# A change to a kernel

A Trainium2 kernel in Tile. Each change is traced through the code before it is run; then its result is given, and at the end why.

## The inputs

From the reference program:

~~~python
D_MODEL = 2048
BATCH = 1
SEQ = 256
DEPTH = 1
N_MIXERS = 4
MEM_LEN = 256
RMS_EPS = 1e-6
NEG = -1e30
BIG = 1e30
SSD_EXPAND = 2
SSD_D_INNER = SSD_EXPAND * D_MODEL
SSD_HEAD_DIM = 64
SSD_N_HEADS = SSD_D_INNER // SSD_HEAD_DIM
SSD_N_GROUPS = 8
SSD_HPG = SSD_N_HEADS // SSD_N_GROUPS
SSD_D_STATE = 128
SSD_CONV = 4
SSD_CHUNK = 128
SSD_CONV_DIM = SSD_D_INNER + 2 * SSD_N_GROUPS * SSD_D_STATE
SSD_IN_DIM = SSD_D_INNER + SSD_CONV_DIM + SSD_N_HEADS
NSA_HEAD_DIM = 128
NSA_N_HEADS = D_MODEL // NSA_HEAD_DIM
NSA_KV_GROUPS = 4
NSA_HPG = NSA_N_HEADS // NSA_KV_GROUPS
NSA_KV_DIM = NSA_KV_GROUPS * NSA_HEAD_DIM
NSA_CMP_BLOCK = 32
NSA_CMP_STRIDE = 16
NSA_CMP_HIDDEN = 256
NSA_SLC_BLOCK = 64
NSA_TOPK = 16
NSA_N_LOCAL = 2
NSA_WINDOW = 512
NSA_Q_BLOCK = 64
NSA_WIN_Q_BLOCK = 128
NSA_IN_DIM = NSA_N_HEADS * NSA_HEAD_DIM + 6 * NSA_KV_DIM + 3 * NSA_N_HEADS
SGU_CHUNK = 128
SGU_WIDTH = 2 * D_MODEL
SGU_GROUPS = 8
SGU_GROUP_DIM = SGU_WIDTH // SGU_GROUPS
XA_HEADS = 4
~~~

The reference program's inputs, by name, type and shape:

~~~text
x: float32 [1, 256, 2048]
mem: float32 [1, 256, 2048]
norm_pre: float32 [1, 3, 2048]
norm_post: float32 [1, 3, 2048]
norm_mem: float32 [1, 2048]
ssd_w_in: float32 [1, 2048, 10304]
ssd_conv_w: float32 [1, 4, 6144]
ssd_conv_b: float32 [1, 6144]
ssd_dt_bias: float32 [1, 64]
ssd_a_log: float32 [1, 64]
ssd_d: float32 [1, 64]
ssd_norm_g: float32 [1, 4096]
ssd_w_out: float32 [1, 4096, 2048]
nsa_w_in: float32 [0, 2048, 5168]
nsa_cmp_pos: float32 [0, 2, 32, 128]
nsa_cmp_w1: float32 [0, 2, 4096, 256]
nsa_cmp_w2: float32 [0, 2, 256, 128]
nsa_w_out: float32 [0, 2048, 2048]
sgu_w_in: float32 [0, 2048, 8192]
sgu_b_in: float32 [0, 8192]
sgu_ln_g: float32 [0, 4096]
sgu_w_spatial: float32 [0, 8, 128, 128]
sgu_b_spatial: float32 [0, 8, 128]
sgu_w_out: float32 [0, 4096, 2048]
pool_w_in: float32 [0, 2048, 2048]
pool_w_group: float32 [0, 4, 512, 512]
pool_scale: float32 [0, 4, 512]
pool_w_out: float32 [0, 2048, 2048]
xa_w_q: float32 [1, 2048, 512]
xa_w_kv: float32 [1, 2048, 1024]
xa_w_o: float32 [1, 512, 2048]
ffn_w_up: float32 [1, 2048, 11264]
ffn_conv_w: float32 [1, 3, 11264]
ffn_conv_b: float32 [1, 11264]
ffn_w_down: float32 [1, 5632, 2048]
~~~

## The kernel

This version passes the check below. Parts that the changes do not touch are left out, as marked.

~~~python
from contextlib import ExitStack
import concourse.bass as bass
import concourse.tile as tile
from concourse import mybir
from concourse._compat import with_exitstack
F32 = mybir.dt.float32
FR = mybir.dt.float32r
I32 = mybir.dt.int32
AF = mybir.ActivationFunctionType
OP = mybir.AluOpType
T = 256
DM = 2048
KD = DM // 128
DI = 4096
NH = 64
# ... lines 16 to 22 left out
GS = 16
# ... lines 24 to 33 left out
        self.lanes, self.pe, self.early, self.late, self.tail, self.opener = [], {}, [], [], [], None
@with_exitstack
def hybrid_layer_kernel(ctx, tc, xT, memT, pvd, alog, w_dt, w_in, w_kv, w_q, w_out, w_o, w_up, w_dn, out):
    nc = tc.nc
    V, S, P, PE = nc.vector, nc.scalar, nc.gpsimd, nc.tensor
    consts = ctx.enter_context(tc.tile_pool(name="consts", bufs=1))
    rawp = ctx.enter_context(tc.tile_pool(name="raw", bufs=RAW_BUFS))
    splitp = ctx.enter_context(tc.tile_pool(name="split", bufs=SPLIT_BUFS))
    psum = ctx.enter_context(tc.tile_pool(name="psum", bufs=1, space=bass.MemoryType.PSUM))
# ... lines 43 to 45 left out
    H = consts.tile([128, KD, 2 * T], FR, name="H")
    G = consts.tile([128, GS, 2 * T], FR, name="G")
# ... lines 48 to 50 left out
    tri = consts.tile([128, 128], F32, name="tri")
    after = consts.tile([128, 128], F32, name="after")
# ... lines 53 to 56 left out
    def col(name, j):
        return pv[:, PV[name] + j:PV[name] + j + 1]
    chunks, hi_t, lo_t, raw_t = [], {}, {}, {}
    state = {"dma": 0, "hi": 0, "lo": 0, "limit": 0}
    def issue_dma(c):
        src, n = chunks[c][:2]
        raw_t[c] = rawp.tile([128, 2048], F32, name="raw")
# ... lines 64 to 70 left out
    def split_hi(c, h):
        kind = chunks[c][2]
        if kind == "dt":
            if h == 0:
                hi = splitp.tile([128, 1024], FR, name="hi")
                lo = splitp.tile([128, 1024], FR, name="lo")
# ... lines 77 to 82 left out
        hi_t[c, h] = splitp.tile([128, 1024], FR, name="hi")
        S.activation(hi_t[c, h][:, :b - a], raw_t[c][:, a:b], AF.Copy)
    def split_lo(c, h):
        kind = chunks[c][2]
# ... lines 87 to 94 left out
        lo_t[c, h] = splitp.tile([128, 1024], FR, name="lo")
# ... lines 96 to 116 left out
    bg = []
    def step(n=1):
        while bg and n:
            if next(bg[0], bg) is bg:
                bg.pop(0)
            else:
                n -= 1
# ... lines 124 to 131 left out
    slots = []
    def new_chunk(src, n, kind="w"):
        chunks.append((src, n, kind))
        return len(chunks) - 1
    def slot():
        slots.append(Slot())
        return len(slots) - 1
# ... lines 139 to 141 left out
    def add_block(src, n, mov, post, lane_of=None):
# ... lines 143 to 147 left out
        PE.matmul(ps, whi, xhi, start=start, stop=False)
        PE.matmul(ps, whi, xlo, start=False, stop=False)
        PE.matmul(ps, wlo, xhi, start=False, stop=stop)
    def hilo(dst, src, scale=None):
        hi, lo = dst
        if scale is None:
            S.activation(hi, src, AF.Copy)
            yield
            V.tensor_tensor(lo, src, hi.bitcast(F32), op=OP.subtract)
        else:
            S.activation(hi, src, AF.Copy, scale=scale)
            yield
            V.scalar_tensor_tensor(lo, src, scale, hi.bitcast(F32), op0=OP.mult, op1=OP.subtract)
    def now(g):
        for _ in g:
            pass
    def halves(t):
        return t[:, 0:T], t[:, T:2 * T]
    class Norm:
        def __init__(self, pool, dim, prior=None, keep=None, name="rb"):
            self.pool, self.dim, self.prior, self.keep, self.name, self.n = pool, dim, prior, keep, name, 0
        def add(self, sq, eng=None, last=False):
            if self.n == 0:
                self.accs = [sq]
            elif last:
                self.accs.append(sq)
# ... lines 174 to 179 stand in the diff
            for t in range(2):
                PE.matmul(self.pss[t][:, 0:1], sq[:, t * 128:(t + 1) * 128], ones, start=(self.n == 0), stop=last)
            self.n += 1
        def pe1(self):
            ps = psum.tile([128, 512], F32, name="ms", bufs=2)
            self.pss = [ps, ps[:, 1:]]
            for t in range(2):
                for i, a in enumerate(self.accs):
                    PE.matmul(ps[:, t:t + 1], a[:, t * 128:(t + 1) * 128], ones, start=(i == 0),
                              stop=(i == len(self.accs) - 1))
            self.root()
        def root(self):
            v = self.pool.tile([128, 2], F32, name="nv", bufs=2)
            r = self.keep if self.keep is not None else self.pool.tile([128, 2], F32, name="nr", bufs=2)
            for t in range(2):
                V.tensor_scalar(v[:, t:t + 1], self.pss[t][:, 0:1], 1.0 / self.dim, EPS if self.prior is None else None,
                                op0=OP.mult, **({"op1": OP.add} if self.prior is None else {}))
            if self.prior is not None:
                q = self.prior
                V.tensor_tensor(v, v, q, op=OP.mult)
                V.tensor_tensor(v, v, q, op=OP.mult)
                V.tensor_scalar(v, v, EPS, None, op0=OP.add)
            P.tensor_tensor(r, v, mhalf, op=OP.pow)
            if self.prior is not None:
                P.tensor_tensor(r, r, self.prior, op=OP.mult)
            self.r = r
        def pe2(self, copy=True):
            ps = psum.tile([128, 512], F32, name="ms", bufs=2)
            for t in range(2):
                PE.transpose(ps[:, t * 128:(t + 1) * 128], self.r[:, t:t + 1].to_broadcast([128, 128]), ident)
            self.wide = ps[:, :T]
            if copy:
                self.rbc = self.pool.tile([128, T], F32, name=self.name, bufs=1 if self.name != "rb" else 2)
                V.tensor_copy(self.rbc, ps[:, :T])
    nc.scalar.dma_start(pv, pvd)
    P.iota(jp, pattern=[[1, 128]], base=0, channel_multiplier=-1)
    V.memset(ones, 1.0)
    V.memset(mhalf, -0.5)
    def make_consts():
        V.tensor_scalar(ident, jp, 0.0, None, op0=OP.is_equal)
        V.tensor_scalar(tri, jp, 0.0, None, op0=OP.is_ge)
        V.tensor_scalar(after, jp, 0.0, None, op0=OP.is_lt)
        V.tensor_tensor(fold, ident[:, 0:64], ident[:, 64:128], op=OP.add)
    phA = ExitStack()
    wA = phA.enter_context(tc.tile_pool(name="wA", bufs=1))
    B = {}
    movG = [G[:, k] for k in range(GS)]
    movH = [H[:, k] for k in range(KD)]
# ... lines 228 to 272 stand in the diff
        for t in range(2):
            PE.matmul(ps[:, t * NH:(t + 1) * NH], B["dtT"][:, t * 128:(t + 1) * 128], fold, start=True, stop=True)
        n = 2 * NH
        w = wA.tile([128, 768], F32, name="D", bufs=2)
        x, a, e, z, z2, p = (w[:, i * n:(i + 1) * n] for i in range(6))
        S.activation(x, ps[:, :n], AF.Copy)
        S.activation(nega, nega, AF.Exp)
        yield
        V.scalar_tensor_tensor(a, x, -1.0, x, op0=OP.mult, op1=OP.min)
        S.activation(e, a, AF.Exp)
        yield
        V.tensor_scalar(a, e, 2.0, None, op0=OP.add)
        V.reciprocal(p, a)
        yield
        V.tensor_tensor(z, e, p, op=OP.mult)
        V.tensor_tensor(z2, z, z, op=OP.mult)
        yield
        V.tensor_scalar(p, z2, 2.0 / 15, None, op0=OP.mult)
        for i in (13, 11, 9, 7, 5, 3):
            V.scalar_tensor_tensor(p, p, 2.0 / i, z2, op0=OP.add, op1=OP.mult)
        V.scalar_tensor_tensor(p, p, 2.0, z, op0=OP.add, op1=OP.mult)
        yield
        dt = dtt.rearrange("p a b -> p (a b)")
        V.scalar_tensor_tensor(dt, x, 0.0, p, op0=OP.max, op1=OP.add)
        B["a"] = a
        for t in range(2):
            V.scalar_tensor_tensor(a[:, t * NH:(t + 1) * NH], dtt[:, t], -1.0, nega, op0=OP.mult, op1=OP.mult)
    def dt3():
        a = B["a"]
        ps = psum.tile([128, 512], F32, name="ms", bufs=2)
        for t in range(2):
# ... lines 304 to 309 stand in the diff
        for t in range(2):
            PE.transpose(ps[0:64, t * 128:(t + 1) * 128], acs[:, t], ident)
        r = wA.tile([64, T], F32, name="rowt", bufs=1)
        S.activation(r, ps[0:64, :T], AF.Copy)
        nc.sync.dma_start(rows_d, r)
    ssd_norm = Norm(wA, DI, keep=ry)
    def conv(ps, blk, dst):
        u = wA.tile([128, T], F32, name="u", bufs=3)
        w = PV["cw"] + 4 * blk
        S.activation(u, ps[:, :T], AF.Identity, bias=col("cb", blk), scale=pv[:, w + 3:w + 4])
        yield
        for j in (2, 1, 0):
            d = 3 - j
            V.scalar_tensor_tensor(u[:, d:], ps[:, :T - d], pv[:, w + j:w + j + 1], u[:, d:],
                                   op0=OP.mult, op1=OP.add)
        S.activation(dst, u, AF.Silu)
    def bc_post(which, blk):
        def post(ps):
            t = wA.tile([128, T], F32, name="xsT", bufs=2)
            yield from conv(ps, blk, t)
            yield
            d = wA.tile([128, 2 * T], FR, name=which, bufs=1)
            yield from hilo(halves(d), t)
            B[which] = d
        return post
    def cb_mm(g):
        def fn():
            ps = psum.tile([128, 512], F32, name="ms", bufs=2)
            b, c = B["BT"], B["CT"]
# ... lines 339 to 348 stand in the diff
        def fn():
            r = wA.tile([128, 2, T], F32, name="rows", bufs=3)
            src = rows_d[2 * i:2 * i + 2]
            nc.sync.dma_start(r, bass.AP(tensor=src.tensor, offset=src.offset, ap=[[0, 128], [T, 2], [1, T]]))
            B["rows", i] = r
        return fn
    def decay(i):
        def fn():
            r = B.pop(("rows", i))
            d = wA.tile([128, 768], F32, name="D", bufs=2)
# ... lines 359 to 376 stand in the diff
            B["M", i] = (mh, ml)
        return fn
    def xs_post(i):
        def post(ps):
            t = wA.tile([128, T], F32, name="xsT", bufs=2)
            yield from conv(ps, i, t)
            B["xsT", i] = t
        return post
    def xs_tr(i):
        def fn():
            t = B["xsT", i]
            ps = psum.tile([128, 512], F32, name="pt", bufs=1)
            for j in range(2):
                PE.transpose(ps[:, j * 128:(j + 1) * 128], t[:, j * 128:(j + 1) * 128], ident)
            B["pt", i] = ps
        return fn
    def xdt(i):
        def fn():
            ps = B.pop(("pt", i))
            f = wA.tile([128, T], F32, name="xd", bufs=1)
            V.tensor_tensor(f.rearrange("p (a h c) -> p a h c", a=2, h=2),
                            ps[:, :T].rearrange("p (a h c) -> p a h c", a=2, h=2),
                            dtt[:, :, 2 * i:2 * i + 2, None].to_broadcast([128, 2, 2, 64]), op=OP.mult)
            d = wA.tile([128, 2 * T], FR, name="xdr", bufs=1)
            yield from hilo(halves(d), f)
            B["xd", i] = d
        return fn
    def y_mm(i):
        def fn():
            mh, ml = B.pop(("M", i))
            d = B.pop(("xd", i))
            ps = psum.tile([128, 512], F32, name="py", bufs=1)
            mm3(ps[:, :], d[:, 0:128], d[:, 256:384], mh[:, 0:512], ml[:, 0:512], True, False)
            mm3(ps[:, 256:512], d[:, 128:256], d[:, 384:512], mh[:, 512:768], ml[:, 512:768], False, True)
            B["y", i] = ps
        return fn
    def z_post(i):
        def post(ps):
            t = wA.tile([128, T], F32, name="sz", bufs=2)
            S.activation(t, ps[:, :T], AF.Silu)
            B["sz", i] = t
        return post
    def y_post(i):
        def fn():
            y = B.pop(("y", i)).rearrange("p (a h l) -> p a h l", a=2, h=2)
            x = B.pop(("xsT", i)).rearrange("p (a l) -> p a l", a=2)
            sz = B.pop(("sz", i))
            t = wA.tile([128, T], F32, name="yt", bufs=1)
            t3 = t.rearrange("p (a l) -> p a l", a=2)
            for h in range(2):
                q = slice(64 * h, 64 * h + 64)
                V.scalar_tensor_tensor(t3[q], x[q], pv[q, PV["dsk"] + i:PV["dsk"] + i + 1], y[q, :, h],
                                       op0=OP.mult, op1=OP.add)
# ... lines 430 to 437 stand in the diff
        if kind == "pe":
            x.pe.setdefault(k, []).append(fn)
        else:
            getattr(x, kind).append(fn)
    order = []
    for g in range(NG):
        order += [("C", g), ("B", g)]
        if g == 0:
            order.append(("dt", 0))
        if g == NG // 2:
            order += [("wo", j) for j in range(KD)]
        for i in range(4 * g, 4 * g + 4):
            order += [("x", i), ("z", i)]
    order += [("wo2", j) for j in range(KD)]
    def wout_post(half, j):
        def post(ps):
            if half == 0:
                S.activation(m[:, j], ps[:, :T], AF.Copy)
# ... lines 456 to 503 stand in the diff
                r = s + 2 if i == 0 else s - 1
                hook(r, "early", load_rows(i))
                hook(r, "early", load_rows(i + 1))
                hook(s + 1 + d, "early", decay(i))
                hook(s + 1 + d, "early", decay(i + 1))
            if i < 2:
                hook(s + 2, "pe", xs_tr(i), 4 if i == 0 else 12)
                hook(s + 2, "late", xdt(i))
                hook(s + 3 if i == 0 else s + 2, "late", mk_m(i))
                hook(s + 4 if i == 0 else s + 3, "pe", y_mm(i), 6 if i == 0 else 10)
                hook(s + 4 if i == 0 else s + 3, "late", y_post(i))
            elif i < NP - 1:
                hook(s + 2, "early", mk_m(i))
                hook(s + 2, "pe", xs_tr(i), 4)
                hook(s + 2, "late", xdt(i))
                hook(s + 3, "pe", y_mm(i), 6)
                hook(s + 3, "late", y_post(i))
            else:
                hook(s + 1, "pe", xs_tr(i), 14)
                hook(s + 1, "late", mk_m(i))
                hook(s + 1, "late", xdt(i))
# ... lines 525 to 536 stand in the diff
        wB = B["wB"] = ctx.enter_context(tc.tile_pool(name="wB", bufs=1))
        B["x"] = wB.tile([128, KD, T], F32, name="x", bufs=1)
        B["n1"] = Norm(wB, DM, prior=ry)
        B["nm"] = Norm(wB, DM, name="rmem")
        B["K"] = B["o"] = wB.tile([128, XH, 2 * T], FR, name="KT", bufs=1)
        B["V"] = wB.tile([128, XH, 2, 2, 128], FR, name="Vt", bufs=1)
        for j in range(4):
            load_t(B["x"], memT, j)
# ... lines 545 to 571 stand in the diff
            wB = B["wB"]
            t = wB.tile([128, T], F32, name="ev", bufs=2)
            V.tensor_tensor(t, ps[:, :T], B["nm"].rbc, op=OP.mult)
            B["vT", h] = t
        return post
    def k_post(h):
        def post(ps):
            t = B["wB"].tile([128, T], F32, name="ev", bufs=2)
            V.tensor_tensor(t, ps[:, :T], B["nm"].rbc, op=OP.mult)
            yield from hilo(halves(B["K"][:, h]), t)
        return post
    def v_tr(h):
        def fn():
            t = B.pop(("vT", h))
            ps = psum.tile([128, 512], F32, name="pt", bufs=1)
            for j in range(2):
                PE.transpose(ps[:, j * 128:(j + 1) * 128], t[:, j * 128:(j + 1) * 128], ident)
            p3 = ps[:, :T].rearrange("p (a b) -> p a b", b=128)
            yield from hilo((B["V"][:, h, 0], B["V"][:, h, 1]), p3)
        return fn
    def q_post(h):
        def post(ps):
# ... lines 594 to 600 stand in the diff
    SC = 128 ** -0.5
    def s_mm(h):
        def fn():
            q = B.pop(("q", h))
            ps = psum.tile([128, 512], F32, name="py", bufs=1)
            for t in range(2):
                mm3(ps[:, t * T:(t + 1) * T], q[:, t * 128:(t + 1) * 128], q[:, T + t * 128:T + (t + 1) * 128],
                    B["K"][:, h, 0:T], B["K"][:, h, T:], True, True)
            B["s", h] = ps
        return fn
    def smax(h):
        def fn():
            wB = B["wB"]
            s3 = B.pop(("s", h)).rearrange("p (t k) -> p t k", t=2)
            mx = wB.tile([128, 2], F32, name="mx", bufs=2)
            sm = wB.tile([128, 2], F32, name="sm", bufs=2)
            yield
            V.tensor_reduce(mx, s3, axis=mybir.AxisListType.X, op=OP.max)
            V.tensor_scalar(mx, mx, -SC, None, op0=OP.mult)
            p = wB.tile([128, 2, T], F32, name="p", bufs=1)
            for t in range(2):
                S.activation(p[:, t], s3[:, t], AF.Exp, bias=mx[:, t:t + 1], scale=SC, accum_out=sm[:, t:t + 1])
            yield
            V.reciprocal(sm, sm)
            for t in range(2):
                V.tensor_scalar(p[:, t], p[:, t], sm[:, t:t + 1], None, op0=OP.mult)
            B["p", h] = p
        return fn
    def p_tr(h):
        def fn():
            p = B.pop(("p", h))
            wB = B["wB"]
            ps = psum.tile([128, 512], F32, name="ms", bufs=2)
            for mt in range(2):
                for t in range(2):
                    PE.transpose(ps[:, mt * T + t * 128:mt * T + (t + 1) * 128], p[:, t, mt * 128:(mt + 1) * 128],
                                 ident)
            pt = wB.tile([128, 2, 2 * T], FR, name="pT", bufs=1)
            yield from hilo((pt[:, 0], pt[:, 1]), ps)
            B["pT", h] = pt
        return fn
    def o_mm(h):
        def fn():
            pt = B.pop(("pT", h))
            v = B["V"]
            ps = psum.tile([128, 512], F32, name="pt", bufs=1)
            for mt in range(2):
                mm3(ps[:, :T], v[:, h, 0, mt], v[:, h, 1, mt], pt[:, 0, mt * T:(mt + 1) * T],
                    pt[:, 1, mt * T:(mt + 1) * T], mt == 0, mt == 1)
            B["op", h] = ps
        return fn
    def o_post(h):
        def fn():
            yield from hilo(halves(B["o"][:, h]), B.pop(("op", h))[:, :T])
        return fn
    at = {}
    for kind, h in (("k", 0), ("k", 1), ("k", 2), ("k", 3), ("v", 0), ("v", 1), ("q", 0), ("q", 1), ("q", 2), ("v", 2),
                    ("q", 3), ("v", 3)):
        if kind == "k":
            at[kind, h] = add_block(w_kv[h], 2048, movH, k_post(h))
        elif kind == "v":
            at[kind, h] = add_block(w_kv[XH + h], 2048, movH, v_post(h))
        else:
            at[kind, h] = add_block(w_q[h], 2048, movG, q_post(h))
    s_k0, s_q0, s_wo = at["k", 0], at["q", 0], at["v", 3] + 1
    hook(s_k0, "pe", lambda: B["nm"].pe1(), 2)
    hook(s_k0, "pe", lambda: B["n1"].pe1(), 6)
    hook(s_k0, "pe", lambda: B["nm"].pe2(), 7)
# ... lines 669 to 677 stand in the diff
    hook(s_q0, "early", lambda: step(10 ** 6))
    hook(s_q0, "pe", lambda: B["n2"].pe1(), 12)
    hook(s_q0, "pe", lambda: B["n2"].pe2(), 16)
    for h in range(XH):
        s = at["q", h]
        hook(s + 1, "pe", s_mm(h), 6)
        hook(s + 1, "late", smax(h))
# ... lines 685 to 688 left out
        else:
            hook(s + 1, "tail", p_tr(h))
    for h in range(XH):
        hook(at["v", h] + 1, "pe", v_tr(h), 2)
    hook(s_wo, "pe", o_mm(XH - 1), 6)
    hook(s_wo, "pe", o_post(XH - 1), 7)
# ... lines 695 to 705 stand in the diff
        def __getitem__(self, k):
            return B["o"][:, k]
        def __len__(self):
            return XH
    for j in range(KD):
        if j % 4 == 0:
            c = new_chunk(w_o[j // 4], 2048)
        s = s_wo if 0 < j < 4 else slot()
        slots[s].lanes.append((c, 4 * (j % 4), MovO(), wo_post(j), None))
    def fconv(ps, blk, dst_name, silu):
        wB = B["wB"]
        t = wB.tile([128, T], F32, name="ev", bufs=2)
        V.tensor_tensor(t, ps[:, :T], B["n4"].rbc, op=OP.mult)
        u = wB.tile([128, T], F32, name="fu", bufs=2)
        w = PV["fw"] + 3 * blk
        S.activation(u, t, AF.Identity, bias=col("fb", blk), scale=pv[:, w + 2:w + 3])
        yield
        for j in (1, 0):
            d = 2 - j
            V.scalar_tensor_tensor(u[:, d:], t[:, :T - d], pv[:, w + j:w + j + 1], u[:, d:],
                                   op0=OP.mult, op1=OP.add)
        if silu:
            s = wB.tile([128, T], F32, name="sg", bufs=2)
            S.activation(s, u, AF.Silu)
            return s
        return u
    def gate_post(f):
        def post(ps):
            B["gate", f] = yield from fconv(ps, f, "sg", True)
        return post
    def val_post(f):
        def post(ps):
            u = yield from fconv(ps, NF + f, "uv", False)
            V.tensor_tensor(u, u, B.pop(("gate", f)), op=OP.mult)
            yield from hilo(halves(G[:, f % GS]), u)
        return post
    def dn_post(si, j):
        def post(ps):
            wB = B["wB"]
            if si == 0:
                S.activation(m[:, j], ps[:, :T], AF.Copy)
                return
            V.tensor_tensor(m[:, j], ps[:, :T], m[:, j], op=OP.add)
# ... lines 749 to 757 stand in the diff
    first_up = len(slots)
    def add_up(f):
        nonlocal up_no
        if f == 0:
            s = add_block(w_up[up_no], 2048, movH, gate_post(f))
            add_block(w_up[up_no + 1], 2048, movH, val_post(f), lane_of=s)
        else:
            add_block(w_up[up_no], 2048, movH, gate_post(f))
            add_block(w_up[up_no + 1], 2048, movH, val_post(f))
# ... lines 767 to 769 left out
    for si, (f0, f1) in enumerate(SETS):
        while done < min(f1 + 1, NF):
            add_up(done)
            done += 1
        for j in range(KD):
            add_block(w_dn[si][j], (f1 - f0) * 128, [G[:, f % GS] for f in range(f0, f1)], dn_post(si, j))
    def chain3():
# ... lines 777 to 790 stand in the diff
        raw_t[c] = rawp.tile([128, 2048], F32, name="raw")
        for h in range(2):
            hi_t[c, h] = splitp.tile([128, 1024], FR, name="hi")
# ... lines 794 to 814 stand in the diff
        need = max(ln[0] for ln in s.lanes) + 1
        state["limit"] = 2 * min(ln[0] for ln in s.lanes) + SPLIT_BUFS
        if hk.opener:
            for ln, ps in prev:
                run(ln[3], ps)
            prev = []
            for fn in hk.pe.pop(0, []):
                run(fn)
            hk.opener()
        split_upto(2 * need)
        for ln, ps in prev:
            if ln[3]:
# ... lines 827 to 836 stand in the diff
        hooks = dict(hk.pe)
        for k in range(nk):
            for ln, ps in zip(lanes, pss):
                for kk in sorted(hooks):
                    if kk <= cnt:
# ... lines 842 to 852 stand in the diff
        prev = list(zip(lanes, pss))
        for fn in hk.late + hk.tail:
            run(fn)
        hi_upto(state["limit"])
        split_upto(state["limit"] - 1)
    for ln, ps in prev:
        run(ln[3], ps)
    n5, wB = B["n5"], B["wB"]
# ... lines 861 to 870 stand in the diff
    def blocks(w, cols):
        k, n = w.shape
        return np.ascontiguousarray(w.reshape(k // 128, 128, n // cols, cols).transpose(2, 1, 0, 3))
    def vec(v):
        return np.asarray(v).reshape(-1, 128).T
    f = {}
    for n, v in (("xT", a["x"]), ("memT", a["mem"])):
        f[n] = np.ascontiguousarray(v[0].T.reshape(KD, 128, T).transpose(1, 0, 2))
    cw = a["ssd_conv_w"][0]
    fw = a["ffn_conv_w"][0]
    dtb = np.zeros((128, 1), np.float32)
    dtb[:NH, 0] = a["ssd_dt_bias"][0]
    f["pvd"] = np.ascontiguousarray(np.concatenate([
# ... lines 884 to 886 left out
        fw.reshape(3, 2 * NF, 128).transpose(2, 1, 0).reshape(128, -1), vec(a["ffn_conv_b"][0]), dtb], axis=1))
    f["alog"] = np.ascontiguousarray(a["ssd_a_log"][0].reshape(1, NH))
# ... lines 889 to 930 left out
~~~

## The check

Each version is built for the chip and then run in the instruction-level simulator with its race detector on. The run must end, and the outputs must be finite and agree with the reference within bounds. A version can fail by a data race, a semaphore race, a deadlock, NaN or inf, wrong values, a read of memory that it has not written, or a refusal by the build. The simulator fills memory that was never written with NaN and refuses most reads of bytes that still belong to an earlier tile. Tile gives a tile its slot at its first write; tiles of one tag take their slots in the order in which the code first writes them, while other ready work may be reordered; a deadlock over slots is found when the kernel is built. The race detector takes semaphore waits and drains, with what follows from them, as order. Queue order serves between TensorE's matmuls and transposes, except in the row-tile case below; on another engine it does not order a compute instruction's write after an earlier compute instruction's read, whatever the distance. It also counts as data races, when nothing orders them, two engines on one PSUM bank and 32-partition quadrant, reads included; two matmuls from different row tiles of one tiling mode into one bank and quadrant; and two Pool instructions in which different Q7 cores both read or both write the same 16 partitions, the cores being counted from each operand's start partition. A wait on an engine's compute instruction covers its earlier compute instructions. Most reads of SBUF or PSUM bytes last written under another tensor's name are refused, padding included.

## Change 1, to the kernel above

~~~diff
--- before.py
+++ after.py
@@ -174,6 +174,8 @@
             else:
                 (eng or V).tensor_tensor(self.accs[0], self.accs[0], sq, op=OP.add)
             self.n += 1
+        def split(self):
+            self.accs = [self.accs[0][:, 0], self.accs[0][:, 1]]
         def pe_add(self, sq, last):
             if self.n == 0:
                 self.pss = [psum.tile([128, 512], F32, name="ms", bufs=2) for _ in range(2)]
@@ -228,45 +230,37 @@
     x_norm = Norm(wA, DM, name="rx")
     def load_t(dst, src, j):
         nc.sync.dma_start(dst[:, 4 * j:4 * j + 4], src[:, 4 * j:4 * j + 4])
-    def x_sq():
-        acc = wA.tile([128, 768], F32, name="D", bufs=2)[:, :512]
-        for j in range(8):
-            sq = acc if j == 0 else wA.tile([128, 2, T], F32, name="rows", bufs=3).rearrange("p a b -> p (a b)")
-            S.activation(sq.rearrange("p (a b) -> p a b", b=T), m[:, 2 * j:2 * j + 2], AF.Square)
-            if j:
-                V.tensor_tensor(acc, acc, sq, op=OP.add)
-        V.tensor_tensor(acc[:, :T], acc[:, :T], acc[:, T:], op=OP.add)
-        x_norm.add(acc[:, :T])
-    def x_h():
-        for k in range(KD):
-            t = wA.tile([128, T], F32, name="u", bufs=3)
-            V.scalar_tensor_tensor(t, m[:, k], col("pre", k), x_norm.rbc, op0=OP.mult, op1=OP.mult)
-            yield from hilo(halves(H[:, k]), t)
-    def scaled(post):
-        def fn(ps):
-            t = wA.tile([128, T], F32, name="yt", bufs=1)
-            V.tensor_tensor(t, ps[:, :T], x_norm.rbc, op=OP.mult)
-            yield
-            g = post(t)
-            if g is not None:
-                yield from g
-        return fn
+    def pair(k, t=None):
+        return (m if t is None else t)[:, 2 * k:2 * k + 2]
+    def x_sq(j):
+        sq = wA.tile([128, 2, T], F32, name="rows", bufs=3)
+        S.activation(sq, pair(j), AF.Square)
+        for k in range(2 * j, 2 * j + 2):
+            V.tensor_scalar(m[:, k], m[:, k], col("pre", k), None, op0=OP.mult)
+        for k in range(2):
+            x_norm.pe_add(sq[:, k], j == KD // 2 - 1 and k == 1)
+    def x_h(j):
+        def fn():
+            V.tensor_tensor(pair(j), pair(j), wide(x_norm.rbc), op=OP.mult)
+            now(hilo((pair(j, H)[:, :, 0:T], pair(j, H)[:, :, T:]), pair(j)))
+        return fn
+    def wide(rbc):
+        return rbc[:, None, :].to_broadcast([128, 2, T])
     dtt = wA.tile([128, 2, NH], F32, name="dtt", bufs=1)
     acs = wA.tile([128, 2, NH], F32, name="acs", bufs=1)
+    nacs = wA.tile([128, 2, NH], F32, name="nacs", bufs=1)
     rem = wA.tile([128, NH], F32, name="rem", bufs=1)
     nega = wA.tile([128, NH], F32, name="nega", bufs=1)
     rows_d = dram.tile([NH, T], F32, name="rows_d")
-    def dt_lane():
-        ps = psum.tile([128, 512], F32, name="pj", bufs=4)
-        for k in range(KD):
-            w = (hi_t if k < 8 else lo_t)[c_dt, 0][:, (k % 8) * 128:(k % 8 + 1) * 128]
-            PE.matmul(ps[:, :T], w, G[:, k, 0:T], start=(k == 0), stop=False)
-            PE.matmul(ps[:, :T], w, G[:, k, T:2 * T], start=False, stop=(k == KD - 1))
-        B["dtp"] = ps
-    def dt1():
+    def dt_mm(c):
+        def fn(ps, k):
+            w = (hi_t if k < 8 else lo_t)[c, 0][:, (k % 8) * 128:(k % 8 + 1) * 128]
+            PE.matmul(ps[:, :T], w, H[:, k, 0:T], start=(k == 0), stop=False)
+            PE.matmul(ps[:, :T], w, H[:, k, T:], start=False, stop=(k == KD - 1))
+        return fn
+    def dt_post(ps):
         t = wA.tile([128, T], F32, name="u", bufs=3)
-        V.tensor_tensor(t, B["dtp"][:, :T], x_norm.rbc, op=OP.mult)
-        S.activation(t, t, AF.Identity, bias=col("dtb", 0))
+        S.activation(t, ps[:, :T], AF.Identity, bias=col("dtb", 0))
         B["dtT"] = t
     def dt2():
         ps = psum.tile([128, 512], F32, name="ms", bufs=2)
@@ -304,6 +298,7 @@
             PE.matmul(ps[:, t * NH:(t + 1) * NH], tri, a[:, t * NH:(t + 1) * NH], start=True, stop=True)
         PE.matmul(ps[:, 2 * NH:3 * NH], after, a[:, :NH], start=True, stop=True)
         V.tensor_copy(acs.rearrange("p a b -> p (a b)"), ps[:, :2 * NH])
+        V.tensor_scalar(nacs.rearrange("p a b -> p (a b)"), ps[:, :2 * NH], -1.0, None, op0=OP.mult)
         S.activation(rem, ps[:, 2 * NH:3 * NH], AF.Copy)
     def dt4():
         ps = psum.tile([128, 512], F32, name="ms", bufs=2)
@@ -339,10 +334,11 @@
             for st, (o, l0) in enumerate(((0, 0), (256, 128))):
                 bh, bl = b[:, st * 128:(st + 1) * 128], b[:, T + st * 128:T + (st + 1) * 128]
                 mm3(ps[:, o:o + T - l0], bh, bl, c[:, l0:T], c[:, T + l0:], True, True)
-            cb = wA.tile([128, 3, 128], F32, name="cbm", bufs=2)
+            cb = wA.tile([128, 3, 2, 128], F32, name="cbm", bufs=2)
             p3 = ps[:, :384].rearrange("p (a b) -> p a b", b=128)
-            V.tensor_tensor(cb[:, 0:3:2], p3[:, 0:3:2], tri[:, None, :].to_broadcast([128, 2, 128]), op=OP.mult)
-            S.activation(cb[:, 1], p3[:, 1], AF.Copy)
+            for h in range(2):
+                V.tensor_tensor(cb[:, 0:3:2, h], p3[:, 0:3:2], tri[:, None, :].to_broadcast([128, 2, 128]), op=OP.mult)
+                S.activation(cb[:, 1, h], p3[:, 1], AF.Copy)
             B["cb", g] = cb
         return fn
     def load_rows(i):
@@ -359,18 +355,16 @@
             d4 = d.rearrange("p (a h l) -> p a h l", a=3, h=2)
             for h in range(2):
                 j = 2 * i + h
-                V.tensor_scalar(d4[:, 0, h], r[:, h, 0:128], acs[:, 0, j:j + 1], 0.0, op0=OP.subtract, op1=OP.min)
-                V.tensor_scalar(d4[:, 1, h], r[:, h, 128:], rem[:, j:j + 1], 0.0, op0=OP.add, op1=OP.min)
-                V.tensor_scalar(d4[:, 2, h], r[:, h, 128:], acs[:, 1, j:j + 1], 0.0, op0=OP.subtract, op1=OP.min)
-            S.activation(d, d, AF.Exp)
+                S.activation(d4[:, 0, h], r[:, h, 0:128], AF.Exp, bias=nacs[:, 0, j:j + 1])
+                S.activation(d4[:, 1, h], r[:, h, 128:], AF.Exp, bias=rem[:, j:j + 1])
+                S.activation(d4[:, 2, h], r[:, h, 128:], AF.Exp, bias=nacs[:, 1, j:j + 1])
             B["D", i] = d
         return fn
     def mk_m(i):
         def fn():
             d = B.pop(("D", i))
-            d4 = d.rearrange("p (a h l) -> p a h l", a=3, h=2)
-            cb = B["cb", i // 4]
-            V.tensor_tensor(d4, d4, cb[:, :, None, :].to_broadcast([128, 3, 2, 128]), op=OP.mult)
+            cb = B["cb", i // 4].rearrange("p a h l -> p (a h l)")
+            V.scalar_tensor_tensor(d, d, 1.0, cb, op0=OP.min, op1=OP.mult)
             mh = wA.tile([128, 768], FR, name="Mh", bufs=1)
             ml = wA.tile([128, 768], FR, name="Ml", bufs=1)
             yield from hilo((mh, ml), d)
@@ -430,8 +424,9 @@
             V.tensor_tensor(t, t, sz, op=OP.mult)
             yield from hilo(halves(G[:, i % GS]), t, col("ng", i))
             sq = wA.tile([128, T], F32, name="sqy", bufs=2)
-            P.tensor_tensor(sq, t, t, op=OP.mult)
-            ssd_norm.add(sq, P)
+            S.activation(sq, t, AF.Square)
+            yield
+            ssd_norm.add(sq)
         return fn
     def hook(s, kind, fn, k=None):
         x = sl(s)
@@ -456,48 +451,35 @@
                 return
             V.tensor_tensor(m[:, j], ps[:, :T], m[:, j], op=OP.add)
             for jj in (() if j < 2 else (0, 1, 2) if j == 2 else (j,)):
-                sq = B["wB"].tile([128, T], F32, name="sqB" if jj else "accB", bufs=2)
+                sq = B["wB"].tile([128, T], F32, name="sqB" if jj else "accB", bufs=2 if jj else 1)
                 S.activation(sq, m[:, jj], AF.Square)
+                S.activation(m[:, jj], m[:, jj], AF.Copy, scale=col("post", jj))
+                yield
                 B["n1"].add(sq, last=jj == KD - 1)
         return post
     pos = {}
     for kind, i in order:
-        pos[kind, i] = pos["C", 0] if (kind, i) == ("B", 0) else slot()
+        pos[kind, i] = 0 if kind in ("B", "dt") and i == 0 else slot()
     def lane(s, src, n, mov, post):
         c = new_chunk(src, n)
         slots[s].lanes.append((c, 0, mov, post, None))
-    first_h = pos["z", 1]
-    wrapped = {}
-    def mov_post(s, key, post):
-        if s >= first_h:
-            return movH, post
-        if s > pos["dt", 0]:
-            return movG, scaled(post)
-        wrapped[key] = scaled(post)
-        return movG, lambda ps: B.__setitem__(key, ps)
     blk_no = 0
     for kind, i in order:
         s = pos[kind, i]
         if kind in ("C", "B"):
             blk = 32 + (8 if kind == "C" else 0) + i
-            lane(s, w_in[blk_no], 2048, *mov_post(s, ("ps", kind), bc_post(kind + "T", blk)))
+            lane(s, w_in[blk_no], 2048, movH, bc_post(kind + "T", blk))
             blk_no += 1
             if kind == "B":
-                hook(s + 2, "pe", cb_mm(i), 8 if i == 0 else 2)
+                hook(s + 2, "pe", cb_mm(i), 2)
         elif kind == "dt":
             c_dt = new_chunk(w_dt, 1024, "dt")
-            slots[s].lanes.append((c_dt, 0, None, None, dt_lane))
-            hook(s, "pe", x_norm.pe1, 0)
-            hook(s, "pe", x_norm.pe2, 0)
-            hook(s, "late", lambda: bg.append(x_h()))
-            for q in ("C", "B"):
-                hook(s, "late", lambda q=q: wrapped["ps", q](B.pop(("ps", q))))
-            hook(s + 1, "early", dt1)
-            hook(s + 1, "pe", dt2, 10)
-            hook(s + 2, "pe", dt3, 6)
-            hook(s + 2, "pe", dt4, 13)
+            slots[s].lanes.append((c_dt, 0, movH, dt_post, dt_mm(c_dt)))
+            hook(s + 1, "pe", dt2, 8)
+            hook(s + 2, "pe", dt3, 4)
+            hook(s + 2, "pe", dt4, 11)
         elif kind == "x":
-            lane(s, w_in[blk_no], 2048, *mov_post(s, None, xs_post(i)))
+            lane(s, w_in[blk_no], 2048, movH, xs_post(i))
             blk_no += 1
             d = 2 if i < 2 else 0
             if i % 2 == 0:
@@ -525,12 +507,11 @@
                 hook(s + 2, "pe", y_mm(i), 6)
                 hook(s + 2, "pe", y_post(i), 7)
         elif kind == "z":
-            lane(s, w_in[blk_no], 2048, *mov_post(s, None, z_post(i)))
+            lane(s, w_in[blk_no], 2048, movH, z_post(i))
             blk_no += 1
         else:
             half = 0 if kind == "wo" else 1
             lane(s, w_out[half * KD + i], 2048, movG, wout_post(half, i))
-    hook(first_h, "early", lambda: step(10 ** 6))
     w2_0 = pos["wo2", 0]
     def open_b():
         phA.close()
@@ -545,27 +526,34 @@
         bg.append(mem_job())
     def mem_job():
         wB = B["wB"]
-        for k in range(KD):
-            x = B["x"][:, k]
-            yield from hilo(halves(H[:, k]), x, col("gmem", k))
-            sq = wB.tile([128, T], F32, name="sqB" if k else "accB", bufs=2)
+        for j in range(KD // 2):
+            x = pair(j, B["x"])
+            for k in range(2):
+                yield from hilo(halves(H[:, 2 * j + k]), x[:, k], col("gmem", 2 * j + k))
+            sq = wB.tile([128, 2, T], F32, name="sq2" if j else "acc2", bufs=2 if j else 1)
             S.activation(sq, x, AF.Square)
-            B["nm"].add(sq, P)
-            if k % 4 == 3:
-                load_t(B["x"], xT, k // 4)
+            yield
+            B["nm"].add(sq)
+            if j % 2:
+                load_t(B["x"], xT, j // 2)
+        B["nm"].split()
     open_slot = w2_0 + 2
     hook(open_slot, "pe", ssd_norm.pe1, 0)
     sl(open_slot).opener = open_b
     hook(w2_0 + KD - 1, "late", lambda: step(10 ** 6))
-    def res_block(k, gpost, rbc, gpre, dst):
+    def res_pair(j, rbc, gpre, dst):
         wB = B["wB"]
-        x = B["x"][:, k]
-        t = wB.tile([128, T], F32, name="rt", bufs=2)
-        V.scalar_tensor_tensor(t, m[:, k], col("post", gpost * KD + k), rbc, op0=OP.mult, op1=OP.mult)
-        (P if k % 2 else V).tensor_tensor(x, x, t, op=OP.add)
-        yield from hilo(halves(dst[:, k]), x, col("pre", gpre * KD + k))
-        sq = wB.tile([128, T], F32, name="accB" if k == 0 else "sqB", bufs=2)
+        x = pair(j, B["x"])
+        V.tensor_tensor(pair(j), pair(j), wide(rbc), op=OP.mult)
+        V.tensor_tensor(x, x, pair(j), op=OP.add)
+        his = [hilo(halves(dst[:, 2 * j + k]), x[:, k], col("pre", gpre * KD + 2 * j + k)) for k in range(2)]
+        for h in his:
+            next(h)
+        sq = wB.tile([128, 2, T], F32, name="acc2" if j == 0 else "sq2", bufs=2 if j else 1)
         S.activation(sq, x, AF.Square)
+        yield
+        for h in his:
+            now(h)
         return sq
     def v_post(h):
         def post(ps):
@@ -594,7 +582,7 @@
             wB = B["wB"]
             t = wB.tile([128, T], F32, name="ev", bufs=2)
             V.tensor_tensor(t, ps[:, :T], B["n2"].rbc, op=OP.mult)
-            q = wB.tile([128, 2 * T], FR, name="q", bufs=2)
+            q = wB.tile([128, 2 * T], FR, name="q", bufs=1)
             yield from hilo(halves(q), t)
             B["q", h] = q
         return post
@@ -669,9 +657,10 @@
     hook(s_k0, "pe", lambda: B["n1"].pe2(), 12)
     def res1():
         B["n2"] = Norm(B["wB"], DM)
-        for k in range(KD):
-            sq = yield from res_block(k, 0, B["n1"].rbc, 1, G)
-            B["n2"].add(sq, P)
+        for j in range(KD // 2):
+            sq = yield from res_pair(j, B["n1"].rbc, 1, G)
+            B["n2"].add(sq)
+        B["n2"].split()
     hook(s_k0, "late", lambda: bg.append(res1()))
     for s in range(s_k0, s_q0 - 1):
         hook(s, "late", lambda: step(4))
@@ -695,11 +684,12 @@
     def wo_post(j):
         def post(ps):
             wB = B["wB"]
-            sq = wB.tile([128, T], F32, name="accB" if j == 0 else "sqB", bufs=2)
+            sq = wB.tile([128, T], F32, name="accB" if j == 0 else "sqB", bufs=2 if j else 1)
             if j == 0:
                 B["n3"] = Norm(wB, DM)
             S.activation(sq, ps[:, :T], AF.Square)
-            S.activation(m[:, j], ps[:, :T], AF.Copy)
+            S.activation(m[:, j], ps[:, :T], AF.Copy, scale=col("post", KD + j))
+            yield
             B["n3"].add(sq, last=j == KD - 1)
         return post
     class MovO:
@@ -749,9 +739,10 @@
             if si == len(SETS) - 1:
                 if j == 0:
                     B["n5"] = Norm(wB, DM)
-                sq = wB.tile([128, T], F32, name="accB" if j == 0 else "sqB", bufs=2)
+                sq = wB.tile([128, T], F32, name="accB" if j == 0 else "sqB", bufs=2 if j else 1)
                 S.activation(sq, m[:, j], AF.Square)
                 S.activation(m[:, j], m[:, j], AF.Copy, scale=col("post", 2 * KD + j))
+                yield
                 B["n5"].add(sq, last=j == KD - 1)
         return post
     up_no = 0
@@ -777,14 +768,20 @@
         B["n3"].pe1()
         B["n3"].pe2()
         B["n4"] = Norm(B["wB"], DM)
-    def res2(k):
-        def fn():
-            B["sq", k] = yield from res_block(k, 1, B["n3"].rbc, 2, H)
+    def res2(j):
+        def fn():
+            B["sq", j] = yield from res_pair(j, B["n3"].rbc, 2, H)
+        return fn
+    def res2_sum(j):
+        def fn():
+            sq = B.pop(("sq", j))
+            for k in range(2):
+                B["n4"].pe_add(sq[:, k], j == KD // 2 - 1 and k == 1)
         return fn
     hook(first_up, "pe", chain3, 0)
-    for k in range(KD):
-        hook(first_up, "pe", res2(k), 2 * k)
-        hook(first_up, "pe", lambda k=k: B["n4"].pe_add(B.pop(("sq", k)), k == KD - 1), 2 * k + 2)
+    for j in range(KD // 2):
+        hook(first_up, "pe", res2(j), 4 * j)
+        hook(first_up, "pe", res2_sum(j), 4 * j + 4)
     hook(first_up, "pe", lambda: B["n4"].root(), 2 * KD)
     hook(first_up, "pe", lambda: B["n4"].pe2(), 2 * KD)
     for c in (0, 1):
@@ -794,21 +791,26 @@
             lo_t[c, h] = splitp.tile([128, 1024], FR, name="lo")
     for j in range(4):
         load_t(m, xT, j)
+    for j in range(4):
         for c in (0, 1):
             nc.sync.dma_start(raw_t[c][:, 512 * j:512 * (j + 1)], chunks[c][0][:, 512 * j:512 * (j + 1)])
-        if j == 0:
-            nc.scalar.dma_start(nega, bass.AP(tensor=alog.tensor, offset=alog.offset, ap=[[0, 128], [1, NH]]))
+    nc.scalar.dma_start(nega, bass.AP(tensor=alog.tensor, offset=alog.offset, ap=[[0, 128], [1, NH]]))
     state.update(dma=2, hi=4, lo=4)
     dma_upto(3)
     make_consts()
-    for j in range(4):
-        for k in range(4 * j, 4 * j + 4):
-            now(hilo(halves(G[:, k]), m[:, k], col("pre", k)))
+    for j in range(KD // 2):
+        x_sq(j)
+    x_norm.root()
+    x_norm.pe2()
+    def w_first(j):
         for c in (0, 1):
             q = slice(512 * (j % 2), 512 * (j % 2) + 512)
-            hi, lo = hi_t[c, j // 2][:, q], lo_t[c, j // 2][:, q]
-            now(hilo((hi, lo), raw_t[c][:, 512 * j:512 * (j + 1)]))
-    x_sq()
+            now(hilo((hi_t[c, j // 2][:, q], lo_t[c, j // 2][:, q]), raw_t[c][:, 512 * j:512 * (j + 1)]))
+    w_first(0)
+    for j in range(KD // 2):
+        hook(0, "pe", x_h(j), 6 * j)
+        if j in (1, 3, 5):
+            hook(0, "pe", lambda j=j: w_first(j // 2 + 1), 6 * j)
     prev = []
     for i, s in enumerate(slots):
         hk = sl(i)
@@ -827,10 +829,7 @@
                 run(ln[3], ps)
         for fn in hk.early:
             run(fn)
-        for ln in s.lanes:
-            if ln[4]:
-                ln[4]()
-        lanes = [ln for ln in s.lanes if not ln[4]]
+        lanes = s.lanes
         nk = max([len(ln[2]) for ln in lanes], default=0)
         cnt = 0
         pss = [psum.tile([128, 512], F32, name="pj", bufs=4) for _ in lanes]
@@ -842,11 +841,14 @@
                         for fn in hooks.pop(kk):
                             run(fn)
                 c, off, mov = ln[0], ln[1], ln[2]
+                cnt += 1
+                if ln[4]:
+                    ln[4](ps, k)
+                    continue
                 x = mov[k]
                 n = len(mov)
                 mm3(ps[:, :T], w_part(c, off + k, 0), w_part(c, off + k, 1), x[:, 0:T], x[:, T:2 * T],
                     k == 0, k == n - 1)
-                cnt += 1
         for kk in sorted(hooks):
             for fn in hooks[kk]:
                 run(fn)
@@ -861,10 +863,9 @@
     n5.pe1()
     n5.pe2(copy=False)
     for j in range(KD // 2):
-        k = slice(2 * j, 2 * j + 2)
-        V.tensor_tensor(m[:, k], m[:, k], n5.wide[:, None, :].to_broadcast([128, 2, T]), op=OP.mult)
-        (P if j in (0, 2, 4) else V).tensor_tensor(m[:, k], B["x"][:, k], m[:, k], op=OP.add)
-        nc.sync.dma_start(out[:, k], m[:, k])
+        V.tensor_tensor(pair(j), pair(j), wide(n5.wide), op=OP.mult)
+        V.tensor_tensor(pair(j), pair(j, B["x"]), pair(j), op=OP.add)
+        nc.sync.dma_start(pair(j, out), pair(j))
 def _layout(inp):
     import numpy as np
     a = {k: np.asarray(v) for k, v in inp.items()}
~~~

### Trace

1. Hunks in order.
- `Norm.split` turns `accs[0]` into two half views.
- The opening is rewritten: `x_sq(j)` squares into `rows` and feeds `pe_add` (two `ms` banks). `x_h(j)` scales `m` and fills `H`. `dt_mm` and `dt_post` replace `dt_lane` and `dt1`, and `nacs` is new.
- `dt3` writes `nacs`.
- `cbm` doubles to [128,3,2,128].
- `decay` takes Exp directly with a bias; `mk_m` clamps afterwards.
- `y_post` squares on ScalarE.
- `wout_post` scales `m` by `post`.
- C0, B0 and dt share slot 0, and all w_in lanes use `movH`.
- `mem_job` and `res_pair` work on pairs with tags `acc2` and `sq2`; `accB` and `q` drop to one buffer.
- `res2` and `res2_sum` hook at 4j and 4j+4.
- The startup order, lane loop and last loop change.

2. Start of the norm. `x_norm.pe_add(sq[:, k], ...)` runs for n=0..15. The first call allocates two `ms` tiles; start is set at n=0 only, and stop at j=7, k=1. Each bank holds one group in column 0, so no second `first_mm` clears its bits. `root` reads both. `pe2` then takes a third `ms` tile, which needs only `root`'s read to finish. `make_consts()` has already made `ident`.

3. Is the square taken before `m` is scaled? `S.activation(sq, pair(j), AF.Square)` is written before the VectorE `tensor_scalar` on `m[:, k]`, and Tile tracks that write after read. The statistic is of x, and `m` then holds x·pre. `x_h` multiplies by `rx`, and `H` receives the normalised value, so dropping `scaled(...)` and the rbc multiply in `dt1` is consistent. `m` is later overwritten by `wout_post(0, j)`; the residual is reloaded from `xT`.

4. Does `H[k]` exist before its matmul? Slot 0 has three lanes and `cnt` rises once per lane.
- k=0: cnt 0 runs `x_h(0)`, giving H[0] and H[1].
- k=2: cnt 6 runs `x_h(1)` before lane 0.
- k=14: cnt 42 runs `x_h(7)`.
- Weights: `w_first(0)` covers k=0..3. Key 6 gives columns 512..1023 (k 4..7) at k=2, key 18 gives k 8..11 at k=6, key 30 gives k 12..15 at k=10. `lambda j=j` binds properly.

Each arrives early enough.

5. The dt lane. `ln[4](ps, k)` starts at k=0 and stops at k=15 into its own `pj` tile. Three lanes take three of four `pj` banks and slot 1 takes the fourth; with `ms` 2, `pt` 1 and `py` 1 the banks total 8. `cnt += 1` precedes the `continue`, so the count stays right.

6. Split buffers: slot 0 now has `need` = 3, so `split_upto(6)` puts dt's hi and lo beside the four halves of chunks 0 and 1. That is five live `hi` tiles. If `SPLIT_BUFS` were 4, the fifth would wait on matmuls of slot 0. The constant stands in lines 24 to 33, which are left out, so this remains open.

7. Schedule after the renumbering. x0 is slot 1, z0 slot 2, x1 slot 3. `dt_post` runs at the start of slot 1 and takes the third `u`; `dt2` reads it at 8 in slot 1. `dt3` and `dt4` follow in slot 2 at 4 and 11, and `load_rows(0)` is early in slot 3, after the `rows_d` write. `cb_mm(0)` in slot 2 follows both posts of slot 1, provided `run` finishes a generator; its body is left out. Decay 0 and 1 in slot 4 take the two `D` tiles, as dt2's tile is freed after `dt3`.

8. Decay. `nacs` is written in `dt3` from the same PSUM columns as `acs`, long before decay. It is a [128,1] SBUF F32 bias, which the Trainium skill's ScalarE page allows. Is the mask still right? In block 0 the exponent is acs[l]−acs[s]; for l ≥ s it is at most 0. For l < s it is positive and no longer clamped before Exp. Over 128 steps it can pass 88, so Exp may reach +inf. `scalar_tensor_tensor(d, d, 1.0, cb, op0=OP.min, op1=OP.mult)` turns inf into 1 before multiplying by tri's 0, so no NaN forms. Block 1, `rem` plus acs, is nonpositive. What remains is a transient inf inside `D`, if the inputs reach that size and intermediate values are checked. The stated check asks that outputs be finite.

9. `cbm` shapes: `cb[:, 0:3:2, h]` and `p3[:, 0:3:2]` are both [128,2,128]. The flattened (a h l) order matches `d4`. VectorE and ScalarE both read the `ms` bank; Tile serialises two engines on one bank, so that pairing is ordered.

10. `post` scaling. For j=2, jj runs 0, 1, 2, then one per j, so all 16 blocks are scaled once, after their Square. `wo_post` scales its copy by KD+j while squaring raw `ps`. `res_pair` accordingly drops its `post` factor, and n1's prior still enters in `root`.

11. Accumulator tags. `accB` with one buffer: n1's is read by `pe1` in s_k0, n3's is first written after s_wo and read in `chain3`, n5's comes later. `acc2`: nm's is read at s_k0 key 2, `res1` starts in s_k0's late hooks, n2's is read at s_q0 key 12, and `res2(0)` comes at first_up. Every holder's reader is emitted before the next writer. For `q`, `s_mm(h)` at key 6 of slot s+1 precedes the next `q_post`.

12. `split()` must run before `pe1`. `mem_job` is drained at slot w2_0+KD−1 late, ahead of nm; `res1` is drained at s_q0 early, ahead of n2. `pe1` then sums both views into columns 0 and 1, one group after the other. The `load_t` of blocks 0..3 at j=1 follows all reads of pairs 0 and 1, and Tile orders it.

13. `res2`: first_up has two lanes, so key 4j falls at k=2j, ahead of H[2j]. At key 4, `res2_sum(0)` was hooked before `res2(1)`. At key 32, `res2_sum(7)` precedes `root`. Each square is popped by its own sum.

14. Space. wB gains `acc2` 2 KiB and `sq2` 4 KiB, and loses `rt` 2, one `q` 2 and one `accB` 1: about +1 KiB. wA gains 3.5 KiB. The full total cannot be formed.

15. Pool work shrinks, so no new Pool pair arises. In the last loop `wide(n5.wide)` is one PSUM input beside SBUF, which is legal.

16. Weighing. No printed line gives a certain fault. The riskiest new access is the unclamped Exp in `decay`, closed for the outputs by `op0=OP.min` in `mk_m`; an inf on the way would be the first failure if intermediates are checked. The fifth live `hi` tile depends on an unseen constant. The forecast is a pass, with moderate confidence.

Verdict before the run: it passes the check (chance of passing: 60 in 100).

### Result

The version produced NaN or inf.

~~~text
NonfiniteError: dt.float32@rows_691_set:[[512, 128], [1, 128]]_acted has 3 nonfinite elements, 0.018310546875%
~~~

## Trying a fix

Step 8 found it. The message's rows operand, pitch 512 and 128 columns, matches the unclamped `AF.Exp` reads of `r` in `decay`; 3 of 16384 elements is its 0.0183 percent. Blocks 0 and 2 share that shape and both hold masked entries, so both need bounding before Exp.

~~~diff
--- before.py
+++ after.py
@@ -356,7 +356,9 @@
             for h in range(2):
                 j = 2 * i + h
-                S.activation(d4[:, 0, h], r[:, h, 0:128], AF.Exp, bias=nacs[:, 0, j:j + 1])
+                V.tensor_scalar(d4[:, 0, h], r[:, h, 0:128], acs[:, 0, j:j + 1], None, op0=OP.min)
+                S.activation(d4[:, 0, h], d4[:, 0, h], AF.Exp, bias=nacs[:, 0, j:j + 1])
                 S.activation(d4[:, 1, h], r[:, h, 128:], AF.Exp, bias=rem[:, j:j + 1])
-                S.activation(d4[:, 2, h], r[:, h, 128:], AF.Exp, bias=nacs[:, 1, j:j + 1])
+                V.tensor_scalar(d4[:, 2, h], r[:, h, 128:], acs[:, 1, j:j + 1], None, op0=OP.min)
+                S.activation(d4[:, 2, h], d4[:, 2, h], AF.Exp, bias=nacs[:, 1, j:j + 1])
             B["D", i] = d
         return fn
~~~

`OP.min` against `acs` caps each exponent of blocks 0 and 2 at 0 once `nacs` is added, so Exp stays at or below 1, and unmasked entries keep their values. Block 1 adds two nonpositive sums. The clamp writes `d4` in place, so no tile or space is added. The added VectorE to ScalarE dependency is tracked by Tile. What remains is a later fault that the early stop hid. Chance of passing: 85 in 100.

The patched version passed the check.

The run confirms that `OP.min` against `acs` in blocks 0 and 2 removes the overflow; on a chip it was not run. It is a cure: no exponent there exceeds 0, and the direct Exp with `nacs` stays. Given up is part of the move off VectorE: four clamps per `decay(i)` return, and four of its six Exps wait for them. The run does not show which of the two blocks overflowed.

## Why change 1 failed

The rule comes from the check's list of failures, which names "NaN or inf" without limiting it to outputs: an inf in an intermediate result, such as this Exp's, can fail the run. Before the change, `op1=OP.min` with 0.0 bounded every exponent in `decay` ahead of `S.activation(d, d, AF.Exp)`.

On a chip, by the code's arithmetic, min turns +inf into 1 and `tri`'s zero removes it, so the output would stay right (not run). The Trainium skill's ScalarE page says that exp overflows far positive.

The trace in hindsight. Step 8 went wrong in its close. It set its own finding aside with "The stated check asks that outputs be finite", which narrows the list of failures. Step 16 repeated the doubt ("if intermediates are checked") and still forecast a pass.

The size of the exponent was also left conditional. fp32 Exp overflows past about 88.7, and a mean step near 0.7 over 127 steps is enough. The steps are softplus values times `exp(alog)`, and after the change nothing printed bounded their sum on the masked half before Exp.

Step 6 left a possible deadlock over a fifth live `hi` tile open. The patched version leaves those lines unchanged and passed, so it was no fault under this check. The hook keys of step 4 and the 3.5 KiB and 1 KiB of step 14 hold.

To carry over. When a change moves a clamp from before an Exp to after it, bound the exponent over the masked entries too. Under a check that counts inf on the way, a later min or zero mask does not save it.
